# A change to a kernel

A Trainium2 kernel in raw Bass. Each change is traced through the code before it is run; then its result is given, and at the end why.

## The inputs

From the reference program:

~~~python
D_MODEL = 1024
BATCH = 1
SEQ = 256
DEPTH = 2
DEC_BATCH = 8
DEC_SEQ = 1
PAST_LEN = 1024
PAGE_SIZE = 128
N_A_LAYERS = DEPTH // 2
N_B_LAYERS = DEPTH - N_A_LAYERS
D_PLE = 256
D_FF = 2816
EPS = 1e-6
SSM_EXPAND = 2
D_INNER = SSM_EXPAND * D_MODEL
SSM_HEAD_DIM = 64
SSM_HEADS = D_INNER // SSM_HEAD_DIM
SSM_GROUPS = 8
HEADS_PER_GROUP = SSM_HEADS // SSM_GROUPS
D_STATE = 128
CONV_W = 4
CONV_DIM = D_INNER + 2 * SSM_GROUPS * D_STATE
SSD_CHUNK = 128
ATT_HEAD_DIM = 64
ATT_HEADS = D_MODEL // ATT_HEAD_DIM
ATT_KV_HEADS = 4
ATT_GROUP = ATT_HEADS // ATT_KV_HEADS
WINDOW = 128
Q_BLOCK = 128
ROPE_THETA = 10000.0
kernel_name = "yoco_mamba2_swa_sink_macaron_decoder_step"
F32 = jnp.float32
~~~

The reference program's inputs, by name, type and shape:

~~~text
x_prompt: float32 [1, 256, 1024]
x_sample: float32 [8, 1, 1024]
state_ssm: float32 [1, 8, 32, 64, 128]
state_conv: float32 [1, 8, 3, 4096]
cache_k: float32 [8, 128, 4, 64]
cache_v: float32 [8, 128, 4, 64]
p_prompt: float32 [2, 1, 256, 256]
p_sample: float32 [2, 8, 1, 256]
ffn1_norm: float32 [2, 1024]
ffn1_wi: float32 [2, 1024, 5632]
ffn1_wo: float32 [2, 2816, 1024]
mix_norm: float32 [2, 1024]
ffn2_norm: float32 [2, 1024]
ffn2_wi: float32 [2, 1024, 5632]
ffn2_wo: float32 [2, 2816, 1024]
ple_norm: float32 [2, 1024]
ple_gate: float32 [2, 1024, 1024]
ple_proj: float32 [2, 256, 1024]
ssm_in: float32 [1, 1024, 6176]
ssm_conv_w: float32 [1, 4, 4096]
ssm_conv_b: float32 [1, 4096]
ssm_dt_bias: float32 [1, 32]
ssm_a_log: float32 [1, 32]
ssm_d: float32 [1, 32]
ssm_norm: float32 [1, 2048]
ssm_out: float32 [1, 2048, 1024]
kv_norm: float32 [1024]
w_kv: float32 [1024, 512]
k_norm: float32 [64]
w_q: float32 [1, 1024, 1024]
q_norm: float32 [1, 64]
attn_sinks: float32 [1, 16]
w_o: float32 [1, 1024, 1024]
~~~

## The kernel

This version passes the check below. Parts that the changes do not touch are left out, as marked.

~~~python
from contextlib import ExitStack
import numpy as np
import concourse.bass as bass
from concourse import mybir
F32 = mybir.dt.float32
F32R = mybir.dt.float32r
ACT = mybir.ActivationFunctionType
ALU = mybir.AluOpType
AX = mybir.AxisListType
P = 128
D = 1024
KT = D // P
T = 256
SEQS = 8
N = T + SEQS
FT = 2816 // P
EPS = 1e-6
HEADS = 32
XT = 16
G = 8
CT = 32
WINDOW = 128
AH = 16
RING = 4
UNIT = KT * P
HALF = UNIT // 2
WARM = 30
SCALE = 64 ** -0.5
STAGES = [("f1i0", 2 * FT), ("f1o0", FT), ("sin", 49), ("sout", XT), ("f2i0", 2 * FT), ("pp0", 2), ("f2o0", FT), ("pg0", 8),
          ("f1i1", 2 * FT), ("kv", 4), ("f1o1", FT), ("q", 8), ("pp1", 2), ("o", 8), ("f2i1", 2 * FT), ("f2o1", FT), ("pg1", 8)]
NU = sum(n for _, n in STAGES)
U0 = {}
for _name, _n in STAGES:
    U0[_name] = sum(n for _, n in STAGES[:len(U0)])
A0, _a = {}, 0
for _name, _n in STAGES:
    A0[_name] = _a
    if not (_name[:3] in ("f1o", "f2o") or _name in ("sout", "o")):
        _a += 4 * _n if _name[:2] == "pp" else _n
A0["end"] = _a
BSTAGE = {"f1o0": 0, "sout": 1, "f2o0": 2, "f1o1": 3, "o": 4, "f2o1": 5}
NORM = {"f1i0": 0, "sin": 1, "f2i0": 2, "pg0": 3, "f1i1": 4, "q": 5, "f2i1": 6, "pg1": 7}
POOLED = ["sin", "f2i0", "pg0", "f1i1", "q", "f2i1", "pg1"]
XREADY = {"f1i0": 0, "sin": 8, "f2i0": 16, "pg0": 24, "f1i1": 32, "q": 40, "f2i1": 48, "pg1": 56}
HREADY = {"f1o0": 0, "sout": FT, "f2o0": FT + XT, "f1o1": 2 * FT + XT, "o": 3 * FT + XT, "f2o1": 3 * FT + XT + 8}
C_ID, C_TRI, C_ONE, C_BLK, C_ROT, C_COS, C_SIN, C_MASK = 0, 128, 256, 384, 512, 640, 640 + N, 640 + 2 * N
C_IND, C_SEL = C_MASK + 384, C_MASK + 388
C_EPS = C_SEL + G
C_WIN = C_EPS + 1
C_EPQ = C_WIN + 38
NC_ = C_EPQ + 1
G_F1, G_MIX, G_F2, G_PLE, G_KV = 0, 16, 32, 48, 64
# ... lines 53 to 66 stand in the diff
DEC_PROD_AT = [14] + [e_ + 3 for e_ in LAST_CONV[1:]]
DEC_AT = [16, 19, 23, 27, 32, 37, 43, 46]
GATE_AT = [19, 22, 26, 30, 36, 46, 48, 50]
NORM_AT = [t_ + 1 for t_ in GATE_AT]
SUMS_AT = [t_ + (g_ in (2, 4)) for g_, t_ in enumerate(NORM_AT)]
ROOT_AT = [NORM_AT[3], NORM_AT[7]]
APPLY_AT = 43
SLOTS = ROOT_AT[1] + 1
SPREAD_AT = [7, 8]
H0_BUF = [0, 1, 2, 0, 1, 2, 1, 1]
H0_FIRST = {9: 1, 13: 2}
H0_NEXT = {0: 3, 1: 4, 2: 5, 4: 6, 6: 7}
def sin_bank(j):
    return j if j < 4 else j + 1 if j < 7 else (j + 1) % 2
def h0_turn(g):
    return H0_BUF[:g + 1].count(H0_BUF[g])
def late_unit(n):
    if n < 17:
        return U0["f2i0"] + 10 + 2 * n
    if n < 40:
        return U0["pp0"] + n - 17
    return U0["f1i1"] + 4 + 5 * (n - 40) // 3
PAIRS = 8
QUERY_BANK = [0, 1, 3, 1, 0, 1, 0, 1]
EMBED_BANK = [0, 1, 2, 2, 6, 4, 5, 2]
FIRST_EMBED_BANK = [4, 5, 6, 7] + [(A0["pp0"] + _m) % 4 for _m in range(4)]
POOL_SQUARES = 3
def squares(stage):
    return 8 * NORM[stage] - POOL_SQUARES
def unit(base, i, j):
    return base + j + 4 * i, (base + j) // RING + i, (base + j) % RING
def trunk_kernel(nc, weights, xT, g1, pT, cst, vec, convst, ssm0, kcT, vc_in, ck, cv,
                 y_out, ssm_p, conv_t, kv_p, ssm_s, conv_h, k_old, v_old, kv_new):
    dtx_rows = nc.dram_tensor("dtx_rows", (G, SEQS * 256), F32, kind="Internal").ap()
    stat_rows = nc.dram_tensor("stat_rows", (G, N), F32, kind="Internal").ap()
    with ExitStack() as ctx:
        def sb(name, shape, dt=F32):
            return ctx.enter_context(nc.sbuf_tensor(name, shape, dt))
        def sem(name):
            return ctx.enter_context(nc.semaphore(name))
        raw = sb("raw", [P, RING, UNIT])
        whi = sb("whi", [P, RING, UNIT], F32R)
        wlo = sb("wlo", [P, RING, UNIT], F32R)
        x = sb("x", [P, KT, N])
        xh = sb("xh", [P, KT, N], F32R)
        xl = sb("xl", [P, KT, N], F32R)
        sq = sb("sq", [P, KT * N])
        with nc.sbuf_tensor("under", [P, 2 * FT * N], F32) as under:
            h0buf = [under[:, o:o + 2048] for o in (0, 8 * N, 22 * N)]
            xraw = under[:, 16 * N:16 * N + 4 * 268].rearrange("p (k n) -> p k n", k=4)
            cbb = [under[:, 16 * N + 1072 + 256 * b:16 * N + 1328 + 256 * b] for b in range(2)]
            ones0, eps0, gain0 = under[:, 43 * N:43 * N + P], under[:, 43 * N + P:43 * N + P + 1], under[:, 43 * N + 132:43 * N + 132 + KT]
            isc = under[:, 40 * N:40 * N + 256]
            crow = under[:, 40 * N + 256:40 * N + 512]
            c_pad = [under[:, 40 * N + 512 + 258 * b:40 * N + 770 + 258 * b] for b in range(2)]
            late_b5 = under[:, 36 * N:36 * N + 2048]
            probs = [under[:, 8 * N + 768 * b:8 * N + 768 * b + 768].rearrange("p (b n) -> p b n", b=2) for b in range(2)]
            spread_q = under[:, 30 * N:35 * N]
            probs_t = [under[:, 8 * N + 1536 + 768 * b:8 * N + 2304 + 768 * b].rearrange("p (b n) -> p b n", b=2) for b in range(2)]
        hh = sb("hh", [P, FT, N], F32R)
        hl = sb("hl", [P, FT, N], F32R)
        xact = sb("xact", [P, CT, N])
        with nc.sbuf_tensor("xh2", [P, KT, N], F32R) as xh2, nc.sbuf_tensor("xl2", [P, KT, N], F32R) as xl2:
            pass
        zs = sb("zs", [P, XT, N])
        ph = sb("ph", [P, 2, N], F32R)
        pl = sb("pl", [P, 2, N], F32R)
        gu = sb("gu", [P, 4, N])
        rstd = sb("rstd", [P, N])
        cs = sb("cs", [P, NC_])
        vs = sb("vs", [P, NV])
        avec = sb("avec", [P, 1])
        gsq = sb("gsq", [P, 2, N])
        small = sb("small", [P, 1024])
        bank = [ctx.enter_context(nc.psum_tensor(f"bank{b}", [P, 512], F32)) for b in range(4)]
        scores_ = ctx.enter_context(nc.psum_tensor("bank45", [P, 2, 512], F32))
        bank += [scores_[:, 0, :], scores_[:, 1, :]]
        turned = ctx.enter_context(nc.psum_tensor("bank67", [P, 2, 512], F32))
        bank += [turned[:, 0, :], turned[:, 1, :]]
        ident, tri, ones = cs[:, C_ID:C_ID + P], cs[:, C_TRI:C_TRI + P], cs[:, C_ONE:C_ONE + P]
# ... lines 147 to 194 left out
        pre_p = sem("pre_p")
        pre_d = sem("pre_d")
        pre_t = sem("pre_t")
        pre_a = sem("pre_a")
# ... lines 199 to 307 left out
        cum4 = hl[:, 17, 0:2 * P]
# ... lines 309 to 378 left out
        def _(pe):
# ... lines 380 to 403 left out
            def sums(stage, b_wait=None):
                if stage == "sin":
# ... lines 406 to 418 left out
            def unit_pair(stage, b_wait, sums_inside=True, rh=xh, rl=xl):
                u = U0[stage]
                banks_ = [(A0[stage] + j) % 4 for j in range(2)] if stage not in ("sin", "q") else [0, 1]
# ... lines 422 to 691 left out
            def chunk_out(k):
# ... lines 693 to 695 left out
                if k == 0:
                    pe.wait_ge(pre_a, 3)
# ... lines 698 to 715 left out
            def decode_rows(g):
# ... lines 717 to 720 left out
                else:
                    pe.wait_ge(pre_a, 3)
# ... lines 723 to 751 left out
            def sin_unit(j):
                u, _, s = unit(U0["sin"], 0, j)
# ... lines 754 to 757 left out
                else:
                    pe.wait_ge(a_free, A0["sin"] + (j - 2 if j < 9 else j + 3))
# ... lines 760 to 762 left out
            def pre_tokens():
                pe.wait_ge(dt_a_step, 5)
                pe.transpose(bank[4][:, 0:64], dd[:, 0:128], ident[0:64, 0:64])
                pe.transpose(bank[4][:, 64:128], dd[:, 128:256], ident[0:64, 0:64]).then_inc(pre_p, 1)
            def pre_sums():
# ... lines 768 to 773 left out
                mm.then_inc(pre_p, 1)
                pe.wait_ge(pre_d, 1)
                pe.matmul(bank[7][:, 0:256], ones[32:64, :], dgl[32:64], start=True, stop=True)
                pe.matmul(bank[6][:, 0:256], ones[0:32, :], dgl[0:32], start=True, stop=True).then_inc(pre_p, 1)
# ... lines 778 to 783 left out
            stage_b("f1o0", FT, "sin")
            for s_ in range(len(SIN)):
                if s_ == 1:
                    unit_pair("sin", 0)
                elif s_ > 1:
                    sin_unit(s_)
                if s_ == PRE_AT:
                    pre_tokens()
                if s_ == PRE_AT + 2:
# ... lines 793 to 883 left out
        def _(act):
            steps = [0]
            def round_unit(u, q, s):
                act.wait_ge(raw_landed[s], q * 16 + 16)
                act.wait_ge(unit_used, u + 1)
                act.activation(whi[:, s, :], raw[:, s, :], ACT.Copy).then_inc(hi_ready, 1)
            def ahead(stage, i, j):
                if U0[stage] + RING + j < NU:
                    round_unit(*unit(U0[stage] + RING, i, j))
            def late_outers(u):
                for n in range(8 * SEQS):
                    q, k = n // 8, n % 8
                    if k < 4 and late_unit(n) == u:
                        if k == 0:
                            act.wait_ge(late_b_in[q % 2], 16 * (q // 2 + 1))
                        for i in (2 * k, 2 * k + 1):
                            part = late_b(q)[:, 256 * i:256 * i + 256]
                            act.activation(part, part, ACT.Copy, scale=dact[:, q, 0, i:i + 1]).then_inc(late_outer, 1)
# ... lines 902 to 914 left out
            def high_x(m, gain, xh=xh):
                act.activation(xh[:, m, :], x[:, m, :], ACT.Copy, scale=vs[:, gain + m:gain + m + 1]).then_inc(xh_ready, 1)
# ... lines 917 to 931 left out
            def ffn_in(stage, out, ffn, aside=None, late_work=False, spread=None):
# ... lines 933 to 935 left out
                def round_h(i, p):
                    act.wait_ge(h_ready, FT * ffn + 2 * i + p + 1)
                    dst = hh[:, 2 * i + p, :] if isinstance(i, int) else hh[:, bass.ds(2 * i + p, 1), :].rearrange("p a n -> p (a n)")
                    act.activation(dst, gu[:, 2 * p + 1, :], ACT.Copy).then_inc(hh_ready, 1)
# ... lines 940 to 998 left out
            def split_p(layer):
                act.wait_ge(p_landed, 16 * (layer + 1))
                act.activation(ph[:, :, :], gsq[:, :, :], ACT.Copy).then_inc(ph_ready, 1)
            act.preload_act_table(ACT.Sqrt)
            act.wait_ge(gain_landed, 16)
            for m in range(KT):
                if m % 2 == 0:
                    act.wait_ge(x_pair[m // 2], 16)
                act.activation(xh[:, m, :], x[:, m, :], ACT.Copy, scale=gain0[:, m:m + 1]).then_inc(xh_ready, 1)
                if m == 1:
                    for u in range(2):
                        act.wait_ge(half_landed[u], 16)
                        act.activation(whi[:, u, 0:HALF], raw[:, u, 0:HALF], ACT.Copy).then_inc(first_hi, 1)
                if m == 3:
                    for u in range(2):
                        act.wait_ge(raw_landed[u], 16)
                        act.activation(whi[:, u, HALF:UNIT], raw[:, u, HALF:UNIT], ACT.Copy).then_inc(hi_ready, 1)
            round_unit(*unit(0, 0, 2))
            for m in range(POOL_SQUARES, KT):
                square_x(m)
            round_unit(*unit(0, 0, 3))
            ffn_in("f1i0", "f1o0", 0)
            ahead_all("f1o0", FT)
            act.wait_ge(w_init, 16)
            split_x(G_MIX, 0, "f1o0", FT)
            root("sin")
            ahead("sin", 0, 0)
            ahead("sin", 0, 1)
            act.activation(avec[:, :], vs[:, V_ALOG:V_ALOG + 1], ACT.Exp).then_inc(dt_a_step, 1)
            act.wait_ge(a_free, A0["sin"] + 1 + 4)
            act.activation(xact[:, 9, 0:66], xact[:, 8, 0:66], ACT.Abs, bias=vs[:, V_DTB:V_DTB + 1]).then_inc(dt_a_step, 1)
            act.activation(xact[:, 10, 0:66], xact[:, 8, 0:66], ACT.Relu, bias=vs[:, V_DTB:V_DTB + 1]).then_inc(dt_a_step, 1)
            act.wait_ge(dt_a_step, 2)
            act.activation(xact[:, 9, 0:66], xact[:, 9, 0:66], ACT.Exp, scale=-1.0).then_inc(dt_a_step, 1)
            act.preload_act_table(ACT.Silu)
            def tap_last(s_, c):
                act.wait_ge(a_free, A0["sin"] + s_ + 1 + 4)
                act.activation(xact[:, CONV_TILE[c], 0:T], xraw[:, c % 4, 3:3 + T], ACT.Identity,
                               scale=vs[:, V_CW + 3 * CT + c:V_CW + 3 * CT + c + 1], bias=vs[:, V_CB + c:V_CB + c + 1]).then_inc(conv_first, 1)
            def conv_silu(c):
                act.wait_ge(conv_sum, 3 * c + 3)
                act.activation(xact[:, CONV_TILE[c], 0:T], xact[:, CONV_TILE[c], 0:T], ACT.Silu).then_inc(conv_act, 1)
            def zsilu(s_, t):
                act.wait_ge(a_free, A0["sin"] + s_ + 1 + 4)
                act.activation(zs[:, t, :], zs[:, t, :], ACT.Silu).then_inc(z_silu, 1)
            def dec_silu(g):
                act.wait_ge(dec_sum, g + 1)
                act.activation(dact[:, g], dsum[g % 2], ACT.Silu)
                if g == 0:
                    act.wait_ge(dec_pad, 1)
                if g >= 2:
                    act.wait_ge(h0_used, g - 1)
                act.activation(c_pad[g % 2][:, 0:258].rearrange("p (i w) -> p i w", i=2)[:, :, 0:97:32],
                               dsum[g % 2][:, 1, :].rearrange("p (i j) -> p i j", i=2), ACT.Silu).then_inc(dec_act, 1)
            def select(k):
                g, c = k // 2, k % 2
                if k == 1:
                    act.wait_ge(pre_d, 4)
                if k >= 2:
                    act.wait_ge(ssd_diff, k - 1)
                act.activation(diffLg[k % 2], diffL[c].bitcast(F32), ACT.Copy, scale=cs[:, C_SEL + g:C_SEL + g + 1]).then_inc(ssd_sel, 1)
            def decay_exp(k):
                act.wait_ge(ssd_diff, k + 1)
                if k >= 2:
                    act.wait_ge(ssd_part, k - 1)
                act.activation(Dm[k % 2], bank[5][:, 0:512], ACT.Exp).then_inc(ssd_exp, 1)
                if k + 1 < 2 * G:
                    select(k + 1)
                    act.wait_ge(ssd_exp, k + 1)
                    act.activation(bank[5][:, 0:512].rearrange("p (h l) -> p h l", h=4),
                                   mask_r.bitcast(F32).unsqueeze(1).to_broadcast([P, 4, P]), ACT.Copy).then_inc(mask_set, 1)
            def copy_rows(g):
                act.wait_ge(h0_used, g + 1)
                if g > 0:
                    act.wait_ge(dec_sel, g)
                act.activation(crow, bank[7][:, 0:256], ACT.Copy).then_inc(dec_copied, 1)
            def high_z(t):
                act.wait_ge(gn_ready, t + 1)
                act.activation(hh[:, t, :], zs[:, t, :], ACT.Copy).then_inc(hh_ready, 1)
            def gather_sizes():
                act.wait_ge(dt_d_step, DT_STEPS - 1)
                for q in range(4):
                    r, c = slice(32 * q, 32 * q + 32), slice(66 * q, 66 * q + 66)
                    act.activation(dd[32:64, c], xact[r, 14, 0:66], ACT.Copy)
            def gather_steps():
                act.wait_ge(dt_d_step, DT_STEPS)
                for q in range(4):
                    r, c = slice(32 * q, 32 * q + 32), slice(66 * q, 66 * q + 66)
                    ins = act.activation(dd[0:32, c], xact[r, 8, 0:66], ACT.Copy)
                ins.then_inc(dt_a_step, 1)
            for s_ in range(SLOTS):
                kind, i = SIN[s_] if s_ < len(SIN) else ("", 0)
                last, li = SIN[s_ - 1] if 0 < s_ <= len(SIN) else ("", 0)
                chunk = s_ in CHUNK_AT[1:]
                if chunk:
                    if last == "z":
                        zsilu(s_ - 1, li)
                    if s_ in DEC_SILU_AT:
                        dec_silu(DEC_SILU_AT.index(s_))
# ... lines 1098 to 1107 stand in the diff
                    for c in range(2):
                        act.activation(dtT[c], bank[4][:, 64 * c + 32:64 * c + 64], ACT.Copy)
                        ins = act.activation(da4[c].rearrange("p (k h) -> p k h", k=4), bank[4][:, 64 * c:64 * c + 32].unsqueeze(1).to_broadcast([P, 4, HEADS]), ACT.Copy)
                    ins.then_inc(pre_t, 1)
                if kind == "conv":
# ... lines 1113 to 1119 stand in the diff
                    conv_silu(SIN[s_ - 2][1])
                if s_ - 1 in CHUNK_AT[1:]:
                    decay_exp(2 * CHUNK_AT.index(s_ - 1) + 1)
                    if SIN[s_ - 2][0] == "conv":
                        conv_silu(SIN[s_ - 2][1])
                if last == "conv" and s_ != CHUNK_AT[0] - 1 and not chunk:
                    conv_silu(li)
                if last == "z" and not chunk and s_ != len(SIN):
                    zsilu(s_ - 1, li)
                if s_ in DEC_SILU_AT and not chunk:
                    dec_silu(DEC_SILU_AT.index(s_))
                if s_ in DEC_AT:
                    copy_rows(DEC_AT.index(s_))
                if s_ == PRE_AT + 3:
                    act.wait_ge(pre_p, 2)
                    act.activation(cum4, bank[2][:, 0:256], ACT.Copy).then_inc(pre_a, 1)
                if s_ == PRE_AT + 5:
                    act.wait_ge(pre_d, 3)
                    act.wait_ge(pre_const, 1)
                    select(0)
                    act.activation(tok[:, :, :, :], tok[:, :, :, :], ACT.Exp).then_inc(pre_a, 1)
                    act.wait_ge(pre_p, 3)
                    act.activation(da_bc[:, :, :], bank[6][:, 0:256], ACT.Exp)
                    for b in range(2):
                        hs = slice(64 * b, 64 * b + 64)
                        spread = lambda ps: ps[hs, 0:256].rearrange("p (s k b) -> p b k s", s=SEQS, b=2)[:, b]
                        act.activation(da_d[hs, :, :], spread(bank[6]), ACT.Exp)
                        ins = act.activation(dt_d[hs, :, :], spread(bank[7]), ACT.Copy)
                    ins.then_inc(pre_a, 1)
                    decay_exp(0)
                if s_ == len(SIN) - 1:
                    zsilu(s_, i)
                groups = [GATE_AT.index(s_)] if s_ in GATE_AT[:G - 1] else []
                if s_ == len(SIN) - 1:
                    groups.append(G - 1)
                for g in groups:
                    act.wait_ge(gated, g + 1)
                    if g > 0:
                        act.wait_ge(gated_sum, g)
                    act.activation(gsq[:, :, :], zs[:, 2 * g:2 * g + 2, :], ACT.Square).then_inc(gated_sq, 1)
                if s_ in ROOT_AT:
                    b = ROOT_AT.index(s_)
                    act.wait_ge(gated_sum, 4 * b + 4)
                    if b:
                        act.wait_ge(stat_out, 16)
                    act.activation(st, bank[2][:, 0:N], ACT.Sqrt, scale=1.0 / 256, bias=eps).then_inc(gated_std, 1)
                if 0 <= s_ - APPLY_AT < 8:
                    if s_ == APPLY_AT:
                        act.wait_ge(h0_used, 4)
                    high_z(s_ - APPLY_AT)
            act.wait_ge(h0_used, G)
            for j in range(XT - 2):
                ahead("sout", 0, j)
                if 3 <= j < 11:
                    high_z(j + 5)
            split_x(G_F2, 1, "sout", XT)
            act.wait_ge(gated_sum, 8)
            act.dma_start(gsq[:, :, :], pT[0]).then_inc(p_landed, 16)
            def dtx_copy():
                act.wait_ge(dtx_tr, 1)
                act.activation(dtxt, bank[5][:, 0:P], ACT.Copy).then_inc(dtx_row, 1)
            ffn_in("f2i0", "f2o0", 1, lambda: [dtx_copy(), split_p(0)], late_work=True)
            for j in range(2):
                ahead("pp0", 0, j)
                late_outers(U0["pp0"] + j)
            ahead_all("f2o0", FT, late_work=True)
            split_x(G_PLE, 2, "f2o0", FT)
            gates("pg0", 0, G_F1 + 8)
            def kv_high(m):
                act.activation(xh[:, m, :], x[:, m, :], ACT.Copy, scale=vs[:, G_KV + m:G_KV + m + 1]).then_inc(kvh_ready, 1)
            ffn_in("f1i1", "f1o1", 2, late_work=True, spread=kv_high)
            for j in range(4):
                ahead("kv", 0, j)
                if j < 2:
                    act.wait_ge(a_free, A0["kv"] + j + 1 + 4)
                    act.activation(gu[:, j, :], kf[:, j, :], ACT.Square).then_inc(k_sq, 1)
            act.wait_ge(k_sum, 1)
            act.activation(gu[:, 2, :], bank[5][:, 0:N], ACT.Sqrt, scale=1.0 / 64, bias=eps)
            act.activation(gu[:, 3, :], bank[6][:, 0:N], ACT.Sqrt, scale=1.0 / 64, bias=eps).then_inc(k_std, 1)
            ahead_all("f1o1", FT)
            act.dma_start(gsq[:, :, :], pT[1]).then_inc(p_landed, 16)
            split_x(G_MIX + 8, 3, "f1o1", FT, ACT.Exp)
            def embed_copy(n):
                j, m = n // 4, n % 4
                if n == 0:
                    act.wait_ge(a_free, A0["pp1"] + 4)
                if m < 3:
                    act.wait_ge(pj_done, 3 * (2 + j) + m + 1)
                else:
                    act.wait_ge(unit_used, U0["pp1"] + j + 1 + RING)
                act.activation(pj[1][n], bank[EMBED_BANK[n]][:, 0:N], ACT.Copy).then_inc(a_free, 1)
            def query_square(t):
                act.wait_ge(unit_used, U0["q"] + t + 1 + RING)
                if t == 0:
                    act.wait_ge(sums_done, NORM["q"] + 1)
                    act.wait_ge(dec_mean, 1)
                act.activation(sq3[:, t, :], bank[QUERY_BANK[t]][:, 0:N], ACT.Square).then_inc(head_sq, 1)
                act.activation(qf[:, t, :], bank[QUERY_BANK[t]][:, 0:N], ACT.Copy).then_inc(a_free, 1)
            def exps(t):
# ... lines 1219 to 1227 left out
                if t + 1 < PAIRS:
                    act.wait_ge(s_exp, t + 1)
                    act.activation(scores_[:, :, 0:384], mask.unsqueeze(1).to_broadcast([P, 2, 384]), ACT.Copy).then_inc(s_mask, 1)
            def copy_turned(t):
                act.wait_ge(p_tr, t + 1)
                act.activation(probs_t[t % 2][:, :, :], turned[:, :, 0:384], ACT.Copy).then_inc(p_read, 1)
            def high_o(t):
                act.wait_ge(pv_done, t + 1)
                act.activation(hh[:, t, 0:T], bank[3][:, 0:T], ACT.Copy).then_inc(hh_ready, 1)
# ... lines 1237 to 1243 left out
            act.activation(vtok, bank[5][:, :].rearrange("p (c n) -> p c n", c=2), ACT.Copy).then_inc(v_tok, 1)
            act.activation(ident_r, ident, ACT.Copy)
            act.activation(mask_all, mask, ACT.Copy).then_inc(mask_ready, 1)
# ... lines 1247 to 1281 left out
            act.activation(hh[:, 0:KT, T:N], o32, ACT.Copy).then_inc(dec_o, 1)
# ... lines 1283 to 1293 left out
        def _(dve):
# ... lines 1295 to 1298 left out
            def ahead(stage, i, j):
                if U0[stage] + RING + j < NU:
                    low_unit(*unit(U0[stage] + RING, i, j))
# ... lines 1302 to 1330 left out
            def take(dst, stage, j, i=0):
                dve.wait_ge(unit_used, U0[stage] + j + 4 * i + 1 + RING)
                src = bank[sin_bank(j) if stage == "sin" else QUERY_BANK[j] if stage == "q" else (A0[stage] + j) % 4]
# ... lines 1334 to 1480 left out
            add_b("f1o0", FT, 0.5, G_MIX, "sin")
# ... lines 1482 to 1486 left out
            def dt_take():
                dve.wait_ge(unit_used, U0["sin"] + 1 + RING)
# ... lines 1489 to 1492 left out
            def dt_series(ks):
                for k in ks:
                    dt_step(dve.scalar_tensor_tensor(out=a_, in0=a_, scalar=1.0 / k, in1=s2_, op0=ALU.add, op1=ALU.mult))
# ... lines 1496 to 1507 left out
            def conv_in(s_, c):
                if c >= 4:
                    dve.wait_ge(tail_copied, c - 3)
                take(xraw[:, c % 4, 3:3 + N], "sin", s_)
# ... lines 1512 to 1519 left out
            def z_take(s_, t):
# ... lines 1521 to 1523 left out
                take(zs[:, t, :], "sin", s_)
# ... lines 1525 to 1530 left out
            def pre_sums():
                dve.wait_ge(pre_p, 2)
# ... lines 1533 to 1536 left out
                dve.wait_ge(pre_a, 1)
                for k in (32, 96):
                    ins = dve.tensor_tensor(cum4[k:k + 32], bank[2][k:k + 32, 0:256], cum4[k:k + 32].bitcast(F32), ALU.subtract)
                link(dve, dve_step, steps, ins)
            def pre_diff(c):
                R = diffR[c].rearrange("p (k l) -> p k l", k=4)
                ind = lambda n0, n1: cs[n0:n1, C_IND:C_IND + 4].unsqueeze(2).to_broadcast([n1 - n0, 4, P])
                cum_ = cum4[:, P * c:P * c + P].bitcast(F32)
# ... lines 1545 to 1547 left out
            def pre_decode():
                dve.wait_ge(pre_a, 2)
                dve.tensor_tensor(tok[:, :, 1, :], tok[:, :, 1, :], small[:, N:N + 64].rearrange("p (c h) -> p c h", c=2), ALU.mult).then_inc(tok_ready, 1)
            def decode_read(g):
                dve.wait_ge(dec_sel, g + 1)
                if g == 0:
                    dve.wait_ge(pre_a, 3)
                if g >= 2:
                    dve.wait_ge(dec_y, g - 1)
                c_ = N + 24 * g
                dve.tensor_tensor(w1[g % 2], bank[2][:, c_ + 16:c_ + 24].unsqueeze(1).to_broadcast([P, 2, SEQS]),
                                  dtx_d[:, g].rearrange("p s t -> p t s"), ALU.mult)
                dve.tensor_tensor(w2[g % 2], bank[2][:, c_:c_ + 16].rearrange("p (k s) -> p k s", k=2), da_d[:, 2 * g:2 * g + 2, :], ALU.mult).then_inc(dec_read, 1)
            def by_head(a):
                return a.rearrange("p (h w) -> p h w", h=4)
            def heads(a):
                return a.unsqueeze(2).to_broadcast([P, 4, 64])
            def chunk_in(k):
                g, c = k // 2, k % 2
                dve.wait_ge(ssd_in, k + 1)
                if k == 0:
                    dve.wait_ge(tok_ready, 1)
                if k >= 2:
                    dve.wait_ge(ssd_part, k - 1)
                dve.tensor_copy(cbb[k % 2], bank[4][:, 0:256])
                dve.tensor_tensor(by_head(xdt[k % 2]), by_head(bank[4][:, 256:512]), heads(dtT[c][:, 4 * g:4 * g + 4]), ALU.mult)
                dve.tensor_tensor(by_head(xte[k % 2]), by_head(bank[4][:, 256:512]), heads(tok[:, c, 1, 4 * g:4 * g + 4]), ALU.mult).then_inc(ssd_read, 1)
            def carry(k):
                g, c = k // 2, k % 2
                dve.wait_ge(ssd_part, k + 1)
                if c == 0:
                    dve.tensor_copy(h1, bank[3][:, 0:256]).then_inc(ssd_carry, 1)
                    return
                if g > 0:
                    dve.wait_ge(ssd_tr, g)
                dve.tensor_tensor(by_head(isc), by_head(bank[3][:, 256:512]), heads(tok[:, 1, 0, 4 * g:4 * g + 4]), ALU.mult).then_inc(ssd_isc, 1)
                link(dve, dve_step, steps, dve.tensor_tensor(by_head(h1), by_head(h1), heads(tok[:, 1, 2, 4 * g:4 * g + 4]), ALU.mult))
                if g >= 2:
                    dve.wait_ge(st_out[g % 2], 16 * (g // 2))
                dve.tensor_tensor(state[:, g % 2, :], h1, bank[3][:, 0:256], ALU.add).then_inc(ssd_carry, 1)
            def decay(k):
                dve.wait_ge(ssd_exp, k + 1)
                dve.wait_ge(ssd_read, k + 1)
                dve.tensor_tensor(by_head(Dm[k % 2]), by_head(Dm[k % 2]), cbb[k % 2][:, 0:128].unsqueeze(1).to_broadcast([P, 4, P]), ALU.mult).then_inc(ssd_mm, 1)
            def finish(g):
                dve.wait_ge(ssd_tr, g + 1)
                for n_ in range(2):
                    xt_ = xact[:, 2 * g + n_, 0:T]
                    ins = dve.scalar_tensor_tensor(out=xt_, in0=xt_, scalar=vs[:, V_D + 2 * g + n_:V_D + 2 * g + n_ + 1],
                                                   in1=bank[6][:, 256 * n_:256 * n_ + 256], op0=ALU.mult, op1=ALU.add)
                ins.then_inc(ssd_y, 1)
            def low_z(t):
                dve.wait_ge(hh_ready, HREADY["sout"] + t + 1)
                dve.tensor_tensor(hl[:, t, :], zs[:, t, :], hh[:, t, :].bitcast(F32), ALU.subtract).then_inc(hl_ready, 1)
            def gate(g):
                dve.wait_ge(z_silu, 2 * g + 2)
                dve.wait_ge(dec_y, g + 1)
                dve.wait_ge(ssd_y, g + 1)
                dve.tensor_tensor(zs[:, 2 * g:2 * g + 2, :], zs[:, 2 * g:2 * g + 2, :], xact[:, 2 * g:2 * g + 2, :], ALU.mult).then_inc(gated, 1)
            def invert_stats(b):
                dve.wait_ge(gated_std, b + 1)
                dve.reciprocal(st, st).then_inc(stat_ready, 1)
            def normed(t):
                dve.scalar_tensor_tensor(out=zs[:, t, :], in0=zs[:, t, :], scalar=vs[:, V_NG + t:V_NG + t + 1],
                                         in1=xact[:, t // 2 * 2, :], op0=ALU.mult, op1=ALU.mult).then_inc(gn_ready, 1)
            for s_ in range(SLOTS):
                kind, i = SIN[s_] if s_ < len(SIN) else ("", 0)
                last, li = SIN[s_ - 1] if 0 < s_ <= len(SIN) else ("", 0)
                if kind == "dt":
                    row_factor("sin")
                    dt_take()
                    ahead("sin", 0, 0)
                if kind == "conv":
                    conv_in(s_, i)
                if kind == "z":
                    z_take(s_, i)
                if s_ - 2 in DEC_AT:
                    decode_read(DEC_AT.index(s_ - 2))
                if s_ == PRE_AT + 3:
                    pre_sums()
                if s_ == PRE_AT + 4:
                    pre_diff(0)
                    pre_diff(1)
                if last == "conv":
                    conv_taps(li)
                chunks = s_ == CHUNK_AT[0] - 1 or s_ in CHUNK_AT[1:] or s_ - 1 in CHUNK_AT or s_ - 2 in CHUNK_AT
                if 0 < s_ < len(SIN) and not chunks:
                    ahead("sin", 0, s_)
# ... lines 1636 to 1648 stand in the diff
                for g in range(G - 1):
                    if s_ == CHUNK_AT[g] + 3:
                        finish(g)
                for g in range(G):
                    if s_ == (CHUNK_AT[g] if g > 0 else CHUNK_AT[0] - 1):
                        chunk_in(2 * g)
                        decay(2 * g)
                    if s_ == CHUNK_AT[g] + 1:
                        chunk_in(2 * g + 1)
                        decay(2 * g + 1)
                        carry(2 * g)
                    if s_ == CHUNK_AT[g] + 2:
                        carry(2 * g + 1)
                if s_ == len(SIN) - 1:
                    finish(G - 1)
                    gate(G - 1)
                if s_ < len(SIN) and chunks:
                    ahead("sin", 0, s_)
                if s_ == CHUNK_AT[5] - 1:
                    invert_stats(0)
                if 0 <= s_ - APPLY_AT < 8:
                    if s_ == APPLY_AT:
                        dve.wait_ge(stat_in, 16)
                        dve.wait_ge(h0_used, 6)
                    normed(s_ - APPLY_AT)
                if 0 <= s_ - APPLY_AT - 1 < 8:
                    low_z(s_ - APPLY_AT - 1)
            invert_stats(1)
            for j in range(XT - 2):
                ahead("sout", 0, j)
                if j == 2:
                    dve.wait_ge(stat_in, 32)
                if 2 <= j < 10:
                    normed(j + 6)
                if 4 <= j < 12:
                    low_z(j + 4)
            add_b("sout", XT, 1.0, G_F2, "f2i0")
            ffn_in("f2i0", "f2o0", 1, lambda: low_p(0))
            embed("pp0", 0)
            ahead_all("f2o0", FT)
            add_b("f2o0", FT, 0.5, G_PLE, "pg0")
            gates("pg0", 0, G_F1 + 8)
            ffn_in("f1i1", "f1o1", 2, late_groups=6, spread=low_kv)
            dve.wait_ge(late_out[1], 16 * SEQS // 2)
            for j in range(4):
                take((kf if j < 2 else vf)[:, j % 2, :], "kv", j)
                ahead("kv", 0, j)
            key_norm()
            ahead_all("f1o1", FT)
            add_b("f1o1", FT, 0.5, G_MIX + 8, "q")
            def by_half(a, b):
                return a.rearrange("p (k b s i) -> p b k s i", k=2, b=2, s=SEQS)[:, b]
            def decode_products():
                dve.wait_ge(roped, PAIRS)
                dve.wait_ge(dec_key, 1)
                for b in range(2):
                    ins = dve.tensor_tensor(by_half(prod, b), qf[:, :, T:N].rearrange("p (k i) s -> p k s i", k=2),
                                            own_k[b].unsqueeze(3).to_broadcast([P, 2, SEQS, 4]), ALU.mult)
                ins.then_inc(dec_d, 1)
            def decode_maxima():
                dve.wait_ge(dec_p, 1)
                dve.wait_ge(r_ready, PAIRS)
                link(dve, dve_step, steps, dve.tensor_scalar(dS, bank[0][:, 0:129], row_r, None, ALU.mult))
                link(dve, dve_step, steps, dve.tensor_reduce(dm[:, 0:1], dS, AX.X, ALU.max))
                link(dve, dve_step, steps, dve.tensor_scalar(dm[:, 0:1], dm[:, 0:1], vs[:, V_SINKD:V_SINKD + 1], None, ALU.max))
                dve.tensor_scalar(dm[:, 1:2], dm[:, 0:1], -1.0, None, ALU.mult).then_inc(dec_a_go, 1)
            def decode_turned():
                dve.wait_ge(dec_p, 2)
                dve.tensor_copy(pTd, bank[0][:, 256:384]).then_inc(dec_d, 1)
            def decode_outputs():
                dve.wait_ge(dec_p, 3)
                for b in range(2):
                    hs = slice(64 * b, 64 * b + 64)
                    by_row = lambda a: a.rearrange("p (k s i) -> p k s i", k=2, s=SEQS)
                    link(dve, dve_step, steps, dve.tensor_tensor(by_row(od[hs, :]), by_half(bank[1][hs, 128:256], b),
                                                                 vf[hs, :, T:N].unsqueeze(3).to_broadcast([64, 2, SEQS, 4]), ALU.mult))
                    ins = dve.tensor_tensor(o32[hs].rearrange("p (k i) s -> p k s i", k=2), by_row(od[hs, :]), by_row(bank[0][hs, 0:64]), ALU.add)
                ins.then_inc(dec_d, 1)
            def decode_prob():
                dve.wait_ge(dec_a, 1)
# ... lines 1729 to 1805 left out
        def _(pool):
# ... lines 1807 to 1831 left out
            add_squares("sin")
# ... lines 1833 to 1852 left out
            def tail_copy(s_, c):
                pool.wait_ge(a_free, A0["sin"] + s_ + 1 + 4)
# ... lines 1855 to 1861 left out
            def dec_products(g):
                pool.wait_ge(dec_act, g + 1)
                if g == 0:
                    pool.wait_ge(pre_a, 3)
# ... lines 1866 to 1883 left out
            for s_ in range(SLOTS):
# ... lines 1885 to 1889 left out
                if s_ < len(SIN) and SIN[s_][0] == "conv":
                    tail_copy(s_, SIN[s_][1])
# ... lines 1892 to 2039 left out
def constants():
# ... lines 2041 to 2051 left out
    c[:, C_SIN:C_SIN + N] = np.sin(ang)
# ... lines 2053 to 2062 left out
def kernel(**inputs):
# ... lines 2064 to 2069 left out
    weights = np.concatenate([
        ffn_units(a["ffn1_wi"][0]), in_b(a["ffn1_wo"][0]),
        in_a(np.tile(ssm_in[:, 6144:6176], (1, 4))), *[(conv_units[CONV_TILE[i]] if kind == "conv" else z_units[i])[None] for kind, i in SIN[1:]],
# ... lines 2073 to 2124 left out
~~~

## The check

Each version is built for the chip and then run in the instruction-level simulator with its race detector on. The run must end, and the outputs must be finite and agree with the reference within bounds. A version can fail by a data race, a semaphore race, a deadlock, NaN or inf, wrong values, a read of memory that it has not written, or a refusal by the build. The simulator fills memory that was never written with NaN and refuses most reads of bytes that still belong to an earlier tile.

## Change 1, to the kernel above

~~~diff
--- before.py
+++ after.py
@@ -53,14 +53,14 @@
 V_CW, V_CB, V_D, V_NG, V_ALOG, V_DTB, V_KN, V_QN, V_SINKD, V_SINK = 72, 200, 232, 248, 264, 265, 266, 267, 268, 269
 NV = 269 + AH
 DT_STEPS = 15
-Z_FIRST = [0, 1, 2]
-Z_AFTER = {0: [3, 4], 1: [5], 2: [6], 3: [7], 4: [8], 5: [9], 6: [10], 7: [11, 12, 13, 14, 15]}
+Z_FIRST = [0, 1, 2, 3]
+Z_AFTER = {0: [4], 1: [5], 2: [6], 3: [7], 4: [8], 5: [9], 6: [10], 7: [11, 12, 13, 14, 15]}
 SIN = [("dt", 0)] + [("z", _t) for _t in Z_FIRST]
 for _g in range(G):
     SIN += [("conv", 4 * _g + _k) for _k in range(4)] + [("z", _t) for _t in Z_AFTER[_g]]
 CONV_TILE = [t_ for _g in range(G) for t_ in (16 + _g, 24 + _g, 2 * _g, 2 * _g + 1)]
 LAST_CONV = [SIN.index(("conv", 4 * _g + 3)) for _g in range(G)]
-PRE_AT = 7
+PRE_AT = 8
 CHUNK_AT = [14, 17, 21, 25, 30, 35, 41, 46]
 DEC_CONV_AT = [e_ + 1 for e_ in LAST_CONV]
 DEC_SILU_AT = [e_ + 2 for e_ in LAST_CONV]
@@ -1098,10 +1098,10 @@
                     act.preload_act_table(ACT.Exp)
                     if last == "z":
                         decay_exp(2 * CHUNK_AT.index(s_))
-                if 1 < s_ < len(SIN) and s_ != 5:
+                if 1 < s_ < len(SIN) and s_ != 6:
                     ahead("sin", 0, s_)
-                if s_ == 4:
-                    ahead("sin", 0, 5)
+                if s_ == 5:
+                    ahead("sin", 0, 6)
                     gather_sizes()
                 if s_ == PRE_AT + 1:
                     act.wait_ge(pre_p, 1)
@@ -1113,7 +1113,7 @@
                     tap_last(s_, i)
                 if chunk and last == "conv":
                     decay_exp(2 * CHUNK_AT.index(s_))
-                if s_ == 4:
+                if s_ == 5:
                     gather_steps()
                 if s_ == CHUNK_AT[0]:
                     decay_exp(1)
@@ -1636,13 +1636,15 @@
                 if s_ == 1:
                     dt_start()
                 if s_ == 2:
-                    dt_series((15, 13, 11, 9))
+                    dt_series((15, 13, 11))
                 if s_ == 3:
-                    dt_series((7, 5, 3))
+                    dt_series((9, 7, 5))
+                if s_ == 4:
+                    dt_series((3,))
                     dt_end()
                 if s_ == PRE_AT + 1:
                     pre_tokens()
-                if s_ == PRE_AT + 6:
+                if s_ == PRE_AT + 5:
                     pre_decode()
                 if s_ in GATE_AT[:G - 1]:
                     gate(GATE_AT.index(s_))
~~~

### Trace

1. The diff, hunk by hunk.
 - `Z_FIRST` gains 3 and `Z_AFTER[0]` drops it, so z3 moves ahead of the first conv group. This touches `SIN`, `LAST_CONV`, `DEC_CONV_AT`, `DEC_SILU_AT`, the weight order in `kernel()`, and the `sin_bank` occupants.
 - `PRE_AT` goes 7 to 8. This touches `pre_p`, `pre_d`, `pre_a`, `pre_t`, `cum4`, `tok`, and banks 2, 4, 5, 6, 7.
 - ACT: the early `ahead("sin", 0, 5)` at slot 4 becomes `ahead("sin", 0, 6)` at slot 5, and `gather_sizes` moves with it.
 - ACT: `gather_steps` moves from slot 4 to slot 5 (`dd`, `dt_a_step`).
 - DVE: the dt series is spread over slots 2, 3 and 4, and `dt_end` moves from slot 3 to 4. `pre_decode` is at `PRE_AT + 5` instead of `PRE_AT + 6`.

2. The slot table.
 - Before: dt 0, z0..z2 at 1..3, conv0..3 at 4..7, z3 and z4 at 8 and 9, conv4..7 at 10..13, z5 at 14.
 - After: dt 0, z0..z3 at 1..4, conv0..3 at 5..8, z4 at 9, conv4..7 at 10..13, z5 at 14.
 - From slot 9 on the lists agree, and the length is still 49, matching `("sin", 49)`.
 - `LAST_CONV` is [8, 13, 18, ...]. `DEC_CONV_AT[0]` is 9 and `DEC_SILU_AT[0]` is 10. `DEC_PROD_AT` and `CHUNK_AT` do not move.
 - The weights are built from `for kind, i in SIN[1:]`, so they follow the new order. That closes the question of a weight mismatch.

3. Dt series. Before, the divisors were 15, 13, 11, 9 | 7, 5, 3. Now they are 15, 13, 11 | 9, 7, 5 | 3, the same seven in the same order, so `DT_STEPS = 15` still counts right. `gather_sizes` waits for 14 and `gather_steps` for 15, both from DVE slot 4 or earlier. ACT reaches them at slot 5, and nothing printed in DVE slots 0 to 4 waits for that gather.

4. ACT rounding order. `ahead` now runs j = 2, 3, 4, 5, then 6 within slot 5. It skips 6 at slot 6 and goes on with 7, so each unit is rounded once and in order. The one brought forward waits until PE has used sin unit 6. PE's `sin_unit(6)` waits for `b_free` 8, which is older work. Its ring slot was refilled by `ahead(2)` on both engines at slot 2. PE's `pre_tokens`, which needs `dt_a_step` 5, comes at slot 8, after unit 6. There is no cycle here.

5. Banks. `sin_bank` gives slot 4 bank 5, slot 5 bank 6, slot 6 bank 7, slot 7 bank 0. Only the occupant's kind changes at slot 4 (z3 instead of conv0). `pre_sums` on PE, now at slot 10, writes banks 6 and 7 after `pe.wait_ge(pre_d, 1)`. DVE's `pre_tokens` at slot 9 stands after the takes of slots 5 and 6. Which line increments `pre_d` first is left out.

6. Where the pre-chain now lands against the conv slots. `PRE_AT + 3` was 10 and is now 11. Before, slot 10 had `last == "z"` (slot 9 is z4). Now slot 11 has `last == "conv"` with `li` = 4, because slot 10 is conv4. Does either engine place conv work between the halves of the handshake?

7. ACT at slot 11, in printed order: `ahead("sin", 0, 11)`, then `tap_last(11, 5)`. Next comes `if last == "conv" and s_ != CHUNK_AT[0] - 1 and not chunk: conv_silu(li)`. Slot 11 is not 13, and `chunk` is false since `CHUNK_AT[1:]` starts at 17. So `conv_silu(4)` is issued and executes `act.wait_ge(conv_sum, 3 * c + 3)`, that is `conv_sum` >= 15. Only afterwards comes `if s_ == PRE_AT + 3:` with `act.wait_ge(pre_p, 2)` and the copy into `cum4` that does `.then_inc(pre_a, 1)`.

8. DVE at slot 11, in printed order: `conv_in(11, 5)`, then `if s_ == PRE_AT + 3: pre_sums()`, and later `if last == "conv": conv_taps(li)`. `pre_sums` holds `dve.wait_ge(pre_p, 2)` and `dve.wait_ge(pre_a, 1)`. So `conv_taps(4)` stands behind a wait for `pre_a` >= 1.

9. Could something else meet either wait? The printed increments of `pre_a` are the `cum4` copy, the `tok` Exp and the last `dt_d` copy, all on ACT, the last two at slot 13. So `pre_a` is 0 until the `cum4` copy. `conv_sum` counts three per tile: ACT puts tap 3 and the bias in `tap_last`, leaving three taps. The body of `conv_taps` is left out, but it is the only DVE call that follows `conv_in` for a tile, and 15 is the count with conv4 complete. After DVE slot 10 only conv0..conv3 have had their `conv_taps` (slots 6 to 9), giving 12. `conv_in(5)` deals with another tile, so it cannot supply the last sums of conv4.

10. The cycle. ACT waits for `conv_sum` 15, which DVE's `conv_taps(4)` must give. DVE waits for `pre_a` 1, which ACT's `cum4` copy must give. Each producer is queued behind the other's consumer on its own in-order stream. The Trainium skill's PSUM page states that the ScalarE and VectorE queues are strict FIFO, so neither passes its blocked instruction.

11. Cross-check with the passing version at slot 10. ACT ran `zsilu(9, 4)` after the chunk tests, needing only `a_free` of slot 9, then the `cum4` copy. DVE ran `pre_sums` with no `conv_taps` behind it in that slot, since `last` was "z". `conv_taps(3)` had run at slot 8. The handshake closed there, and the shift by one slot is what interleaves it.

12. The remaining places, at slot 13. DVE `pre_decode` waits for `pre_a` 2 from ACT's `tok` Exp in the same slot. ACT skips `conv_silu` there through `s_ != CHUNK_AT[0] - 1`. Its `tap_last(13, 7)` needs only the take that DVE makes first in the slot. `chunk_in(0)` follows `pre_decode`, as `tok_ready` needs. This place would hold. `SPREAD_AT` is used in left-out lines and cannot be judged.

13. Weighing. Steps 6 to 10 give a two-engine cycle at slot 11, met on every schedule and before any chunk output exists. No earlier race or value fault appears in the printed lines. The one thing not printed is the body of `conv_taps`, and the count 3c+3 leaves little room for another producer. The forecast is that ACT and DVE stall against each other and the run does not end.

Verdict before the run: it deadlocks (chance of passing: 3 in 100).

### Result

The version deadlocked.

~~~text
DeadlockException: Deadlock detected!
simulate(): machine quiescent with 46 timeline(s) still parked — deadlock:
  core 0 I-10409: parked on SemWait { wait: SyncWait { sync_type: semaphore, id: 107, ant_name: Some("a_free"), wait_mode: sem_ge_imm, wait_value: Some(61), wait_reg: None }, receive_overhead_ns: 35 }
  core 0 I-11133: parked on SemWait { wait: SyncWait { sync_type: semaphore, id: 105, ant_name: Some("lo_ready"), wait_mode: sem_ge_reg, wait_value: None, wait_reg: Some("SP_tmp_89") }, receive_overhead_ns: 0 }
  core 0 I-1126: parked on SemWait { wait: SyncWait { sync_type: semaphore, id: 107, ant_name: Some("a_free"), wait_mode: sem_ge_imm, wait_value: Some(61), wait_reg: None }, receive_overhead_ns: 29 }
[cut]
~~~

## Trying a fix

Steps 7 to 10 found this cycle. The two waits for `a_free` 61 (44 + 17) fit it: DVE's slot 11 take gives 60, and its slot 12 take, behind `pre_sums`, never comes. The message is cut before any `conv_sum` or `pre_a` line. ACT must give `pre_a` 1 before waiting for `conv_sum` 15.

~~~diff
--- before.py
+++ after.py
@@ -1123,4 +1123,7 @@
                     if SIN[s_ - 2][0] == "conv":
                         conv_silu(SIN[s_ - 2][1])
+                if s_ == PRE_AT + 3:
+                    act.wait_ge(pre_p, 2)
+                    act.activation(cum4, bank[2][:, 0:256], ACT.Copy).then_inc(pre_a, 1)
                 if last == "conv" and s_ != CHUNK_AT[0] - 1 and not chunk:
                     conv_silu(li)
@@ -1131,7 +1134,4 @@
                 if s_ in DEC_AT:
                     copy_rows(DEC_AT.index(s_))
-                if s_ == PRE_AT + 3:
-                    act.wait_ge(pre_p, 2)
-                    act.activation(cum4, bank[2][:, 0:256], ACT.Copy).then_inc(pre_a, 1)
                 if s_ == PRE_AT + 5:
                     act.wait_ge(pre_d, 3)
~~~

The `cum4` copy now needs only `pre_p` 2 from PE's slot 10, so DVE can finish `pre_sums` and reach `conv_taps(4)`, after which `conv_silu(4)` proceeds. No count or buffer changes. At slot 13 ACT's second block waits for no `conv_sum` of that slot. The left-out PE and Pool lines, notably those placing the first chunk, could still hide an ordering fault. A pass is more likely than not. Chance of passing: 77 in 100.

The patched version passed the check.

The run confirms that moving the `cum4` copy ahead of `conv_silu(4)` ends the stall; the patched version was not run on a chip. It cures the fault and keeps every line of the change. It gives up `conv_silu(4)` running before `pre_p` 2. "needs only `pre_p` 2" names the copy's own wait alone: in ACT's stream the copy still stands behind `tap_last(11, 5)` and its `a_free` 60. "ACT must give" is too strong: `conv_taps(4)` ahead of `pre_sums()` is another untested order.

## Why change 1 failed

Two in-order engines deadlock when each producer stands behind a wait for the other's. The rule comes from the order of the code plus the Trainium skill's PSUM page, which makes the ScalarE and VectorE queues strict FIFO.

Before the change these lines were protected by their slot: the handshake fell just after a z slot, with no `conv_silu` or `conv_taps` in it. A chip would hang too (not run).

The trace in hindsight. The forecast was right, and steps 6 to 10 decided it; they hold. Step 9 rested on the left-out body of `conv_taps`. The patched version supports that inference, because moving the `cum4` copy alone removes the stall. Step 5 left the first `pre_d` increment open, and step 12 left `SPREAD_AT` open; the same lines stand in the patched version, so neither failed the check. Step 13's "The one thing not printed" is false: steps 5 and 12 name other left-out lines. Step 12's slot 13 handshake also stands there and held.

To carry over. When a schedule list or an offset such as `PRE_AT` shifts, list for each affected slot the order of waits and increments on every engine that takes part. Check that there is no cycle in which each engine waits before it gives what the next one waits for. Here the handshake on `pre_a` met the one on `conv_sum` in opposite order on ACT and DVE.
